# A change to a kernel

A Trainium2 kernel in Tile for eight cores. Each change is traced through the code before it is run; then its result is given, and at the end why.

## The inputs

From the reference program:

~~~python
D_MODEL = 2048
BATCH = 1
SEQ = 512
DEPTH = 1
MIX_WIDTH = D_MODEL
CONV_CH = MIX_WIDTH // 2
CONV_GROUPS = 8
CONV_K = 31
GDN_HEAD_DIM = 128
GDN_V_HEADS = (MIX_WIDTH // 2) // GDN_HEAD_DIM
GDN_QK_HEADS = GDN_V_HEADS // 2
GDN_K_WIDTH = GDN_QK_HEADS * GDN_HEAD_DIM
GDN_V_WIDTH = GDN_V_HEADS * GDN_HEAD_DIM
SHORT_CONV_K = 4
CHUNK = 64
D_FF = ((8 * D_MODEL // 3 + 255) // 256) * 256
FFN_CONV_K = 3
EPS = 1e-6
IN_WIDTH = 2 * CONV_CH + 2 * GDN_K_WIDTH + 2 * GDN_V_WIDTH + 2 * GDN_V_HEADS
kernel_name = "hymba_style_conformer_conv_gated_deltanet_convffn"
_drawn_inputs = setup_float32
def setup_float32(seed: int = 0) -> dict:
    key = jax.random.key(0)
    ks = jax.random.split(key, 24)
    L = DEPTH
    def nrm(k, shape, scale):
        return jax.random.normal(k, shape, jnp.float32) * scale
    dt = jnp.exp(jax.random.uniform(ks[10], (L, GDN_V_HEADS), jnp.float32,
                                    np.log(1e-3).astype(np.float32), np.log(1e-1).astype(np.float32)))
    return {
        "x": nrm(ks[0], (BATCH, SEQ, D_MODEL), 1.0),
        "mix_norm_g": 1.0 + nrm(ks[1], (L, D_MODEL), 0.02),
        "w_in": nrm(ks[2], (L, D_MODEL, IN_WIDTH), D_MODEL ** -0.5),
        "conv_dw_w": nrm(ks[3], (L, CONV_K, CONV_CH), CONV_K ** -0.5),
        "conv_dw_b": nrm(ks[4], (L, CONV_CH), 0.02),
        "conv_ln_g": 1.0 + nrm(ks[5], (L, CONV_CH), 0.02),
        "conv_ln_b": nrm(ks[6], (L, CONV_CH), 0.02),
        "conv_pw_w": nrm(ks[7], (L, CONV_CH, CONV_CH), CONV_CH ** -0.5),
        "conv_pw_b": nrm(ks[8], (L, CONV_CH), 0.02),
        "gdn_conv_w": nrm(ks[9], (L, SHORT_CONV_K, 2 * GDN_K_WIDTH + GDN_V_WIDTH), SHORT_CONV_K ** -0.5),
        "gdn_a_log": jnp.log(jax.random.uniform(ks[11], (L, GDN_V_HEADS), jnp.float32, 1.0, 16.0)),
        "gdn_dt_bias": dt + jnp.log(-jnp.expm1(-dt)),
        "gdn_norm_g": 1.0 + nrm(ks[12], (L, GDN_HEAD_DIM), 0.02),
        "w_out": nrm(ks[13], (L, MIX_WIDTH, D_MODEL), MIX_WIDTH ** -0.5),
        "ffn_norm_g": 1.0 + nrm(ks[14], (L, D_MODEL), 0.02),
        "w_up": nrm(ks[15], (L, D_MODEL, 2 * D_FF), D_MODEL ** -0.5),
        "ffn_conv_w": nrm(ks[16], (L, FFN_CONV_K, D_FF), FFN_CONV_K ** -0.5),
        "ffn_conv_b": nrm(ks[17], (L, D_FF), 0.02),
        "w_down": nrm(ks[18], (L, D_FF, D_MODEL), D_FF ** -0.5),
        "final_norm_g": 1.0 + nrm(ks[19], (D_MODEL,), 0.02),
    }
def setup_float32(seed=0):
    import zlib
    import numpy as np
    out = dict(_drawn_inputs(seed))
    spreads = {}
    factors = {'mix_norm_g': 3.407,
     'conv_dw_b': 19.443,
     'conv_ln_g': 44.416,
     'conv_ln_b': 52.816,
     'conv_pw_b': 35.264,
     'gdn_norm_g': 7.378,
     'ffn_norm_g': 11.71,
     'ffn_conv_b': 16.857,
     'final_norm_g': 8.491}
    for name, (base, spread) in spreads.items():
        noise = np.random.default_rng([zlib.crc32(name.encode()), seed]).standard_normal(out[name].shape)
        drawn = base * np.exp(spread * noise) if base else spread * noise
        out[name] = __import__('jax').numpy.asarray(drawn.astype(out[name].dtype))
    for name, factor in factors.items():
        out[name] = (out[name] * factor).astype(out[name].dtype)
    return out
def setup_inputs():
    return {k: jnp.asarray(v).astype(jnp.bfloat16) for k, v in setup_float32(0).items()}
~~~

## The kernel

This version passes the check below. Parts that the changes do not touch are left out, as marked.

~~~python
from concourse import mybir
import concourse.bass as bass
BF = mybir.dt.bfloat16
F32 = mybir.dt.float32
I32 = mybir.dt.int32
ALU = mybir.AluOpType
ACTF = mybir.ActivationFunctionType
GRP = [list(range(8))]
EPS = 1e-6
AX8 = ("core_a", "core_b", "hbm")
def input_shard_spec():
    return {
        "ffn_norm_g": (None, AX8),
        "conv_dw_w": (None, None, AX8),
        "conv_dw_b": (None, AX8),
        "conv_ln_g": (None, AX8),
        "conv_ln_b": (None, AX8),
        "conv_pw_w": (None, None, AX8),
        "conv_pw_b": (None, AX8),
        "w_out": (None, None, AX8),
        "ffn_conv_w": (None, None, AX8),
        "ffn_conv_b": (None, AX8),
        "w_down": (None, AX8, None),
    }
def kernel(tc, ins, outs):
    nc = tc.nc
    out = outs[0]
    PE, DVE, ACT, POOL, SP = nc.tensor, nc.vector, nc.scalar, nc.gpsimd, nc.sync
    with tc.sbuf_pool(name="keep", bufs=1) as kp, tc.psum_pool(name="ps", bufs=1) as pp:
        mix_cm = tc.sbuf_pool(name="mix", bufs=1)
        mp = mix_cm.__enter__()
        def T(shape, dt=BF, name=None, pool=None, tag=None, bufs=None):
            kw = {}
            if tag is not None:
                kw["tag"] = tag
            if bufs is not None:
                kw["bufs"] = bufs
            return (pool or mp).tile(shape, dt, name=name, **kw)
        def PS(shape, dt=F32, name=None, tag="ps", bufs=4):
            return pp.tile(shape, dt, name=name, tag=tag, bufs=bufs)
        def sync_dep(inst, on, why):
            tc.add_manual_dep(inst.ins, on.ins.name, mybir.DependencyInfo(mybir.DependencyClass.Sync, mybir.DependencyReason.DATA),
                              reason=why)
        win = ins["w_in"][0]
        x2 = [T([128, 4, 2, 512], name=f"x{i}", tag=f"x{i}") for i in range(2)]
        xsrc = ins["x"][0].rearrange("(t p) (c d) -> p t c d", p=128, c=4)
        wkq = T([128, 16, 2, 128], name="wkq", tag="w0")
        wba = T([128, 16, 16], name="wba")
        prm1 = T([16, 128], name="prm1")
        prma = T([12, 128], name="prma")
        prmc = T([31, 128], name="prmc")
        prmb = T([5, 128], name="prmb")
        prm3 = T([26, 128], name="prm3")
        alog = T([128, 2, 8], name="alog")
        ii = T([128, 128], I32, name="ii")
        jj = T([128, 128], I32, name="jj")
        epst = T([128, 1], F32, name="epst", pool=kp)
        onesb = T([128, 512], name="onesb", pool=kp)
        gw = ins["gdn_conv_w"][0]
        def xs(t, c):
            return x2[c // 2][:, t, c % 2, :]
        def ld_w(dst, off, rows=slice(0, 2048)):
            return SP.dma_start(out=dst, in_=win[rows, off].rearrange("(k p) c -> p k c", p=128))
        def rsqrt(dst, src, scale):
            n = dst.shape[0]
            ACT.activation(dst, src, ACTF.Ln, scale=scale, bias=epst[0:n])
            ACT.activation(dst, dst, ACTF.Exp, scale=-0.5)
        xg = T([128, 16, 512], name="xg")
        ss = T([128, 4, 4], F32, name="ss")
        with tc.manual_schedule():
            ACT.dma_start(out=prm1[:], in_=ins["mix_norm_g"][0].rearrange("(r c) -> r c", c=128))
            ACT.preload_act_table_set("natural_log_exp_and_others")
            POOL.iota(ii[:], [[1, 128]], base=0, channel_multiplier=0)
            POOL.iota(jj[:], [[0, 128]], base=0, channel_multiplier=1)
            SP.dma_start(out=x2[0][:, :, 0, :], in_=xsrc[:, :, 0, :])
            pid = SP.partition_id()
            hp = pid // 2
            for c in range(4):
                if c:
                    SP.dma_start(out=x2[c // 2][:, :, c % 2, :], in_=xsrc[:, :, c, :])
                rows = slice(c * 512, (c + 1) * 512)
                ld_w(wkq[:, 4 * c:4 * c + 4, 0, :], bass.ds(hp * 128 + 2560, 128), rows)
                ld_w(wkq[:, 4 * c:4 * c + 4, 1, :], bass.ds(hp * 128 + 2048, 128), rows)
            SP.dma_start(out=wba[:], in_=win[:, 5120:5136].rearrange("(k p) c -> p k c", p=128))
            wag = T([128, 16, 2, 128], name="wag", tag="w1")
            ld_w(wag[:, :, 1, :], bass.ds(pid * 128 + 1024, 128))
            ld_w(wag[:, :, 0, :], bass.ds(pid * 128, 128))
            pidg = POOL.partition_id()
            hpg = pidg // 2
            POOL.dma_start(out=prma[0:4, :], in_=gw[:, bass.ds(hpg * 128 + 512, 128)])
            POOL.dma_start(out=prma[4:8, :], in_=gw[:, bass.ds(hpg * 128, 128)])
            POOL.dma_start(out=prma[8:12, :], in_=gw[:, bass.ds(pidg * 128 + 1024, 128)])
            POOL.dma_start(out=prmc[:], in_=ins["conv_dw_w"][0])
            POOL.dma_start(out=alog[:, 0, :], in_=ins["gdn_a_log"][:, :].to_broadcast([128, 8]))
            POOL.dma_start(out=alog[:, 1, :], in_=ins["gdn_dt_bias"][:, :].to_broadcast([128, 8]))
            for i, nm in enumerate(["conv_dw_b", "conv_ln_g", "conv_ln_b", "conv_pw_b", "gdn_norm_g"]):
                POOL.dma_start(out=prmb[i:i + 1, :], in_=ins[nm][:, :])
            DVE.memset(onesb[:], 1.0)
            DVE.memset(epst[:], EPS)
            iif = T([128, 128], name="iif")
            jjf = T([128, 128], name="jjf")
            DVE.tensor_copy(iif[:], ii[:])
            DVE.tensor_copy(jjf[:], jj[:])
            identb = T([128, 128], name="identb", pool=kp)
            DVE.tensor_tensor(identb[:], iif[:], jjf[:], ALU.is_equal)
            pwarm = PS([128, 512], name="pwarm")
            for i in range(6):
                PE.matmul(pwarm[:], onesb[:, 0:128], onesb[:], start=True, stop=True)
            pst = PS([128, 16], BF, name="pst")
            PE.transpose(pst[:], prm1[:], identb[0:16, 0:16])
            gmix = T([128, 16], F32, name="gmix")
            ACT.copy(gmix[:], pst[:])
            identf = T([128, 128], F32, name="identf", pool=kp)
            DVE.tensor_tensor(identf[:], iif[:], jjf[:], ALU.is_equal)
            onesf = T([128, 128], F32, name="onesf", pool=kp)
            DVE.memset(onesf[:], 1.0)
            uf = T([128, 128], F32, name="uf")
            DVE.tensor_tensor(uf[:], iif[:], jjf[:], ALU.is_ge)
            minc = T([128, 128], name="minc")
            DVE.tensor_tensor(minc[:], iif[:], jjf[:], ALU.is_ge)
            mstr = T([128, 128], name="mstr")
            DVE.tensor_tensor(mstr[:], jjf[:], iif[:], ALU.is_gt)
            xo = T([128, 128], I32, name="xo")
            DVE.tensor_tensor(xo[:], ii[:], jj[:], ALU.bitwise_xor)
            yl = T([128, 128], name="yl")
            DVE.tensor_tensor(yl[:], xo[:], mstr[:], ALU.mult)
            cmat = T([128, 128], name="cmat")
            onesm = T([128, 128], name="onesm")
            lmask = T([128, 7, 128], name="lmask")
            tmpm = T([128, 4, 128], name="tmpm", tag="A1")
            def lm(ls):
                for l in ls:
                    DVE.tensor_scalar(tmpm[:, l % 4, :], yl[:], float(1 << l), -1.0, ALU.is_ge, ALU.mult)
                for l in ls:
                    DVE.scalar_tensor_tensor(lmask[:, l, :], yl[:], float(2 << l), tmpm[:, l % 4, :], ALU.is_lt, ALU.mult)
            def squares(c):
                for t in range(4):
                    if t % 2 == 0:
                        junk = T([128, 512], name=f"junk{c}{t}", tag="SQ", bufs=2)
                        DVE.scalar_tensor_tensor(junk[:], xs(t, c), 1.0, xs(t, c), ALU.mult, ALU.mult, accum_out=ss[:, t, c:c + 1])
                    else:
                        junk = T([128, 512], name=f"junk{c}{t}", tag="SG", bufs=2)
                        ACT.activation(junk[:], xs(t, c), ACTF.Square, accum_out=ss[:, t, c:c + 1])
            sst = T([128, 4], F32, name="sst")
            rst = T([128, 4], F32, name="rst")
            rsb = T([128, 512], F32, name="rsb")
            psr = PS([128, 512], name="psr", tag="acc")
            dgt = T([128, 4, 128], F32, name="dgt", tag="f32", bufs=5)
            def row_rstd():
                DVE.tensor_reduce(sst[:], ss[:], mybir.AxisListType.X, ALU.add)
                rsqrt(rst[:], sst[:], 1.0 / 2048)
                for c in range(4):
                    DVE.tensor_scalar(dgt[:, c, :], identf[:], rst[:, c:c + 1], None, ALU.mult)
            def row_bcast():
                for c in range(4):
                    PE.matmul(psr[:, c * 128:(c + 1) * 128], onesf[:], dgt[:, c, :], start=True, stop=True)
            psk = PS([128, 512], name="psk", tag="acc")
            psq = PS([128, 512], name="psq", tag="acc")
            dgs = T([128, 12, 128], name="dgs")
            for c in range(4):
                for kk in range(4):
                    k = 4 * c + kk
                    px = PS([128, 4, 128], BF, name=f"px{k}")
                    for t in range(4):
                        PE.transpose(px[:, t, :], xs(t, c)[:, kk * 128:(kk + 1) * 128], identb[:])
                    xv = xg[:, k, :].rearrange("p (t f) -> p t f", t=4)
                    if k % 2 == 0:
                        DVE.tensor_scalar(xv, px[:], gmix[:, k:k + 1], None, ALU.mult)
                    else:
                        ACT.activation(xv, px[:], ACTF.Copy, scale=gmix[:, k:k + 1])
                if c < 3:
                    squares(c)
                if c == 2:
                    squares(3)
                if c == 3:
                    row_rstd()
                for kk in range(4):
                    k = 4 * c + kk
                    PE.matmul(psk[:], wkq[:, k, 0, :], xg[:, k, :], start=(k == 0), stop=(k == 15))
                    PE.matmul(psq[:], wkq[:, k, 1, :], xg[:, k, :], start=(k == 0), stop=(k == 15))
                if c == 0:
                    lm((0, 1, 2, 3))
                    DVE.tensor_scalar(cmat[:], identf[:], -1.0 / 128, None, ALU.add)
                    DVE.memset(onesm[:], 1.0 / 128)
                if c == 1:
                    psta = PS([128, 12], BF, name="psta")
                    PE.transpose(psta[:], prma[:], identb[0:12, 0:12])
                    prmA = T([128, 12], F32, name="prmA")
                    DVE.tensor_copy(prmA[:], psta[:])
                    for i in range(4):
                        DVE.tensor_scalar(dgs[:, i, :], identb[:], prmA[:, i:i + 1], None, ALU.mult)
                if c == 2:
                    pstc = PS([128, 31], BF, name="pstc")
                    PE.transpose(pstc[:], prmc[:], identb[0:31, 0:31])
                    prmC = T([128, 31], F32, name="prmC")
                    ACT.copy(prmC[:], pstc[:])
            row_bcast()
            for i in range(4, 8):
                DVE.tensor_scalar(dgs[:, i, :], identb[:], prmA[:, i:i + 1], None, ALU.mult)
            dgw = T([128, 31, 128], name="dgw", tag="x0")
            for i in range(31):
                POOL.tensor_scalar(dgw[:, i, :], cmat[:], prmC[:, i:i + 1], None, ALU.mult)
        wvz = T([128, 16, 2, 128], name="wvz", tag="w2")
        ld_w(wvz[:, :, 0, :], bass.ds(pid * 128 + 3072, 128))
        ld_w(wvz[:, :, 1, :], bass.ds(pid * 128 + 4096, 128))
        wpw = T([128, 8, 128], name="wpw")
        SP.dma_start(out=wpw[:], in_=ins["conv_pw_w"][0].rearrange("(k p) c -> p k c", p=128))
        xr = T([128, 4, 256], name="xr")
        SP.dma_start(out=xr[:], in_=ins["x"][0, :, bass.ds(pid * 256, 256)].rearrange("(t p) c -> p t c", p=128))
        POOL.memset(prm3[:], 0.0)
        SP.dma_start(out=prm3[0:2, :], in_=ins["ffn_norm_g"][0].rearrange("(r c) -> r c", c=128))
        for w in range(3):
            SP.dma_start(out=prm3[2 + 5 * w:7 + 5 * w, :],
                         in_=ins["ffn_conv_w"][0, w, 0:640].rearrange("(r c) -> r c", c=128))
        SP.dma_start(out=prm3[17:22, :], in_=ins["ffn_conv_b"][0, 0:640].rearrange("(r c) -> r c", c=128))
        SP.dma_start(out=prm3[22:25, 0:64], in_=ins["ffn_conv_w"][0, :, 640:704])
        SP.dma_start(out=prm3[25:26, 0:64], in_=ins["ffn_conv_b"][:, 640:704])
        g8 = T([8, 256], name="g8")
        SP.dma_start(out=g8[:], in_=ins["final_norm_g"][:].rearrange("(q f) -> q f", q=8))
        chain = []
        wup = T([128, 16, 2, 704], name="wup", pool=kp)
        wupt = T([128, 16, 2, 64], name="wupt", pool=kp)
        for k in range(0, 16, 2):
            rows = slice(k * 128, (k + 2) * 128)
            for s in range(2):
                d = SP.dma_start(out=wup[:, k:k + 2, s, :],
                                 in_=ins["w_up"][0, rows, bass.ds(pid * 704 + 5632 * s, 704)].rearrange(
                                     "(k p) c -> p k c", p=128))
                if len(chain) > 1:
                    sync_dep(d, chain[-2], "few loads in flight, so that exchanges do not queue behind them")
                chain.append(d)
        wo = [T([128, 8, 256], name=f"wo{i}", pool=kp, tag=f"xgh1{i}") for i in range(2)]
        def load_wo():
            for i in range(2):
                SP.dma_start(out=wo[1 - i][:], in_=ins["w_out"][0, 1024 - 1024 * i:2048 - 1024 * i, :].rearrange(
                    "(k p) c -> p k c", p=128))
        ENG = {mybir.EngineType.PE, mybir.EngineType.Activation, mybir.EngineType.DVE}
        man = tc.manual_schedule(engines=ENG)
        man.__enter__()
        def clampy(src, nm, n=512):
            y = T([128, n], name=f"y{nm}", tag="YC", bufs=2)
            DVE.tensor_scalar(y[:], src, -43.0, None, ALU.max)
            return y
        def sig1(y, nm, n=512):
            e = T([128, n], F32, name=f"e{nm}", tag="f32", bufs=5)
            ACT.activation(e[:], y[:], ACTF.Exp, scale=-1.0)
            return e
        def sig2(e):
            ACT.activation(e[:], e[:], ACTF.Ln, bias=1.0)
        def sig3(e, nm, n=512):
            g = T([128, n], name=f"g{nm}", tag="SG", bufs=2)
            ACT.activation(g[:], e[:], ACTF.Exp, scale=-1.0)
            return g
        def sigm(y, nm, n=512):
            e = sig1(y, nm, n)
            sig2(e)
            return sig3(e, nm, n)
        def scaled(psrc, nm):
            buf = T([128, 515], name=f"cb{nm}")
            DVE.memset(buf[:, 0:3], 0.0)
            DVE.tensor_tensor(buf[:, 3:515], psrc[:], rsb[:], ALU.mult)
            return buf
        def short_conv(buf, d0, nm, t0=0, n=512):
            pc = PS([128, n], name=f"pc{nm}")
            for j in range(4):
                PE.matmul(pc[:], dgs[:, d0 + j, :], buf[:, t0 + j:t0 + j + n], start=(j == 0), stop=(j == 3))
            return pc
        class Proj:
            def __init__(self, w, s, nm, tk=slice(0, 512)):
                self.w, self.s, self.nm, self.tk, self.p = w, s, nm, tk, None
            def go(self, k0, k1):
                if self.p is None:
                    self.p = PS([128, self.tk.stop - self.tk.start], name=f"pj{self.nm}", tag="acc")
                for k in range(k0, k1):
                    PE.matmul(self.p[:], self.w[:, k, self.s, :], xg[:, k, self.tk], start=(k == 0), stop=(k == 15))
        pg, pa = Proj(wag, 1, "g"), Proj(wag, 0, "a")
        pv = Proj(wvz, 0, "v")
        pz = [Proj(wvz, 1, f"z{h}", slice(256 * h, 256 * h + 256)) for h in range(2)]
# ... lines 279 to 294 left out
        yy = T([128, 2, 4], F32, name="yy")
        DVE.tensor_scalar(yy[:, 0, :], as_[:], al[:, 1:2], None, ALU.add)
        DVE.tensor_scalar(yy[:, 1, :], bs[:], -1.0, None, ALU.mult)
        ya = T([128, 2, 4], F32, name="ya")
# ... lines 299 to 309 left out
        sp = T([128, 2, 4], F32, name="sp")
        DVE.scalar_tensor_tensor(sp[:], yy[:], 0.0, yl2[:], ALU.max, ALU.add)
        gg = T([128, 4], F32, name="gg")
        DVE.tensor_scalar(gg[:], sp[:, 0, :], ea[:], -1.0, ALU.mult, ALU.mult)
# ... lines 314 to 358 left out
        nl = T([128, 7, 4, 128], name="nl", tag="x1")
        idb2 = identb[:].unsqueeze(1).to_broadcast([128, 2, 128])
        ptt = PS([128, 4, 128], BF, name="ptt")
        tn = [T([128, 2, 128], name=f"tn0{h}", tag=f"tn{h}", bufs=2) for h in range(2)]
        tt = [T([128, 2, 128], name=f"tt0{h}", tag=f"tt{h}", bufs=2) for h in range(2)]
        def level_mask(l, h):
            cs = slice(2 * h, 2 * h + 2)
            (DVE if l < 2 else POOL).tensor_tensor(nl[:, l, cs], lb[:, cs], lmask[:, l, :].unsqueeze(1).to_broadcast([128, 2, 128]), ALU.mult)
        for h in range(2):
# ... lines 368 to 372 left out
            level_mask(0, h)
            DVE.tensor_tensor(tn[h][:], nl[:, 0, cs], idb2, ALU.add)
        for h in range(2):
            cs = slice(2 * h, 2 * h + 2)
            for c in range(2):
                PE.transpose(ptt[:, 2 * h + c, :], tn[h][:, c, :], identb[:])
            pv.go(6 + 2 * h, 8 + 2 * h)
            ACT.copy(tt[h][:], ptt[:, cs])
# ... lines 381 to 383 left out
        def later(fn, cost=0.0):
            fill.append((cost, fn))
        def F(us):
            while fill and us > 0:
                cost, fn = fill.pop(0)
                fn()
                us -= cost
            while fill and fill[0][0] == 0.0:
                fill.pop(0)[1]()
        def mm(pj, k0, k1):
            for k in range(k0, k1):
                later(lambda k=k: pj.go(k, k + 1), 0.263 * (pj.tk.stop - pj.tk.start) / 512)
        V = {}
        def sig_steps(key, y, n=512):
            def a():
                V["e" + key] = sig1(y(), key, n)
            def b():
                sig2(V["e" + key])
            def c():
                V["g" + key] = sig3(V["e" + key], key, n)
            return a, b, c
        def ag_in():
            V["ag"] = T([128, 512], name="ag", tag="A2")
            DVE.tensor_tensor(V["ag"][:], pg.p[:], rsb[:], ALU.mult)
            V["yag"] = clampy(V["ag"][:], "a")
        def ub_in():
            av = T([128, 512], name="av", tag="A1")
            DVE.tensor_tensor(av[:], pa.p[:], rsb[:], ALU.mult)
            ub = T([128, 542], name="ub")
            DVE.memset(ub[:, 0:30], 0.0)
            DVE.tensor_tensor(ub[:, 30:542], V["ga"][:], av[:], ALU.mult)
            V["ub"] = ub
        def facs():
            fac = T([128, 4, 4], F32, name="fac")
            DVE.tensor_copy(fac[:, 0, :], lnb[:])
            DVE.tensor_copy(fac[:, 3, :], pgr[:, :, 127])
            DVE.tensor_tensor(fac[:, 1, :], lnb[:], gc[:], ALU.add)
            DVE.tensor_tensor(fac[:, 2, :], fac[:, 3, :], gc[:], ALU.subtract)
            V["ef"] = T([128, 4, 4], F32, name="ef")
            ACT.activation(V["ef"][:], fac[:], ACTF.Exp)
            V["dmn"] = T([128, 4, 128], F32, name="dmn", tag="dmn")
            DVE.tensor_scalar(V["dmn"][:], dif[:], 0.0, None, ALU.min)
        def eg_():
            V["eg"] = T([128, 4, 128], name="eg")
            ACT.activation(V["eg"][:], pgr[:], ACTF.Exp)
        def dT_():
            V["dT"] = T([128, 4, 128], name="dT")
            ACT.activation(V["dT"][:], V["dmn"][:], ACTF.Exp)
            DVE.tensor_tensor(V["dT"][:], V["dT"][:], minc[:].unsqueeze(1).to_broadcast([128, 4, 128]), ALU.mult)
        def dgs_v():
            for i in range(8, 12):
                DVE.tensor_scalar(dgs[:, i, :], identb[:], prmA[:, i:i + 1], None, ALU.mult)
        prm = T([128, 5], F32, name="prm")
        cb = T([128, 1], F32, name="cb")
        def col(i):
            return prm[:, i:i + 1]
        def conv_par():
            pstb = PS([128, 5], BF, name="pstb")
            PE.transpose(pstb[:], prmb[:], identb[0:5, 0:5])
            DVE.tensor_copy(prm[:], pstb[:])
            dwb = T([128, 1], name="dwb")
            DVE.tensor_copy(dwb[:], pstb[:, 0:1])
            V["dwb"] = dwb
        def conv_par2():
            dwb = V["dwb"]
            pcb = PS([128, 1], name="pcb")
            PE.matmul(pcb[:], cmat[:], dwb[:], start=True, stop=True)
            DVE.tensor_copy(cb[:], pcb[:])
        pus = {}
        def conv_mm(h, j):
            if j == 0:
                pus[h] = PS([128, 256], name=f"pu{h}", tag="acc")
            PE.matmul(pus[h][:], dgw[:, j, :], V["ub"][:, j + 256 * h:j + 256 * h + 256], start=(j == 0), stop=(j == 30))
        def gather(dst, src, stream, pat="R p f -> S p R f"):
            with tc.collective(replica_groups=GRP, shared_outs=[dst], sems=1, stream=stream) as cc:
                inc = cc.remote_dma_broadcast_einops(dst, src, remote_sem=cc.sems[0], repeat=pat)
                cc.wait_inc(cc.sems[0], inc, acquire=[dst])
# ... lines 461 to 463 left out
        def tail(h):
            W = {}
            def s1():
                W["sq"] = T([128, 256], name=f"sqc{h}", tag="SQ", bufs=2)
                ACT.activation(W["sq"][:], pus[h][:], ACTF.Square, bias=cb[:])
            def s2():
                pvr = PS([128, 256], name=f"pvr{h}")
                PE.matmul(pvr[:], onesm[:], W["sq"][:], start=True, stop=True)
                W["rl"] = T([128, 256], F32, name=f"rl{h}", tag="f32", bufs=5)
                rsqrt(W["rl"][:], pvr[:], 1.0)
            def s3(mid=None):
                un = T([128, 256], F32, name=f"un{h}", tag="f32", bufs=5)
                DVE.scalar_tensor_tensor(un[:], pus[h][:], cb[:], W["rl"][:], ALU.add, ALU.mult)
                if mid:
                    mid()
                DVE.tensor_scalar(un[:], un[:], col(1), col(2), ALU.mult, ALU.add)
                W["un"] = un
                W["y"] = clampy(un[:], f"u{h}", 256)
            def s4(*mids):
                e = sig1(W["y"], f"u{h}", 256)
                if mids:
                    mids[0]()
                sig2(e)
                if mids:
                    mids[1]()
                W["g"] = sig3(e, f"u{h}", 256)
            def s5():
                um = T([128, 256], name=f"umine{h}")
                DVE.tensor_tensor(um[:], W["un"][:], W["g"][:], ALU.mult)
                gather(uall[:, :, h * 256:(h + 1) * 256], um[:], f"u{h}")
            return s1, s2, s3, s4, s5
        pps = {}
        def pointwise(h, k0=0, k1=8):
            tk = slice(h * 256, (h + 1) * 256)
            if k0 == 0:
                pps[h] = PS([128, 256], name=f"pp{h}", tag="acc")
            pp_ = pps[h]
            for k in range(k0, k1):
                PE.matmul(pp_[:], wpw[:, k, :], uall[:, k, tk], start=(k == 0), stop=(k == 7))
            if k1 < 8:
                return
            am = T([128, 256], name=f"amine{h}")
            ACT.activation(am[:], pp_[:], ACTF.Identity, bias=col(3))
            gather(aall[:, :, tk], am[:], f"a{h}")
        def kt():
            pkt = PS([128, 4, 128], BF, name="pkt")
            for c in range(4):
                PE.transpose(pkt[:, c, :], kn[:, c, :], identb[:])
            kT = T([128, 4, 128], name="kT", tag="YC", bufs=2)
            ACT.copy(kT[:], pkt[:])
            V["kbg"] = T([128, 4, 128], name="kbg")
            V["kd"] = T([128, 4, 128], name="kd")
            for nm, i in (("kbg", 1), ("kd", 2)):
                POOL.tensor_tensor(V[nm][:], kT[:], V["ef"][:, i, :].unsqueeze(2).to_broadcast([128, 4, 128]), ALU.mult)
        def v1():
            V["vb0"] = scaled(pv.p, "v")
        def v2():
            V["pcv"] = short_conv(V["vb0"], 8, "v")
            V["yv"] = clampy(V["pcv"][:], "v")
        def v4():
            pvt = PS([128, 4, 128], BF, name="pvt")
            for c in range(4):
                PE.transpose(pvt[:, c, :], V["vs"][:, c * 128:(c + 1) * 128], identb[:])
            V["vb"] = T([128, 4, 128], name="vb")
            for c in range(4):
                DVE.tensor_scalar(V["vb"][:, c, :], pvt[:, c, :], V["ef"][:, 0, c:c + 1], None, ALU.mult)
        def q2():
            V["pcq"] = short_conv(qb, 4, "q")
            V["yq"] = clampy(V["pcq"][:], "q")
        def v3():
            V["vs"] = T([128, 512], name="sv")
            DVE.tensor_tensor(V["vs"][:], V["pcv"][:], V["gv"][:], ALU.mult)
        def q3():
            V["qs"] = T([128, 512], name="sq")
            DVE.tensor_tensor(V["qs"][:], V["pcq"][:], V["gq"][:], ALU.mult)
            V["sqq"] = T([128, 512], name="sqq", tag="SQ", bufs=2)
            DVE.tensor_tensor(V["sqq"][:], V["qs"][:], V["qs"][:], ALU.mult)
        def q4():
            pn = PS([128, 512], name="pnq")
            PE.matmul(pn[:], onesb[:, 0:128], V["sqq"][:], start=True, stop=True)
            r = T([128, 512], F32, name="rq", tag="f32", bufs=5)
            rsqrt(r[:], pn[:], 1.0)
            V["qn"] = T([128, 4, 128], name="qn")
            DVE.scalar_tensor_tensor(V["qn"][:].rearrange("p c f -> p (c f)"), V["qs"][:], 128.0 ** -0.5, r[:], ALU.mult, ALU.mult)
        def q5():
            pqk = PS([128, 4, 128], name="pqk")
            for c in range(4):
                PE.matmul(pqk[:, c, :], kn[:, c, :], V["qn"][:, c, :], start=True, stop=True)
            V["qk"] = T([128, 4, 128], name="qk")
            DVE.tensor_tensor(V["qk"][:], pqk[:], V["dT"][:], ALU.mult)
            V["qg"] = T([128, 4, 128], name="qg")
            POOL.tensor_tensor(V["qg"][:], V["qn"][:], V["eg"][:], ALU.mult)
        zs = T([128, 512], name="zs")
        def z1(h):
            tk = slice(h * 256, h * 256 + 256)
            V[f"zz{h}"] = T([128, 256], name=f"zz{h}", tag=f"A{2 - h}")
            DVE.tensor_tensor(V[f"zz{h}"][:], pz[h].p[:], rsb[:, tk], ALU.mult)
            V[f"yz{h}"] = clampy(V[f"zz{h}"][:], f"z{h}", 256)
        z3 = [sig_steps(f"z{h}", lambda h=h: V[f"yz{h}"], 256) for h in range(2)]
        def z2(h):
            DVE.tensor_tensor(zs[:, h * 256:h * 256 + 256], V[f"zz{h}"][:], V[f"gz{h}"][:], ALU.mult)
        t0, t1 = tail(0), tail(1)
        def cm(h, j0, j1):
            for j in range(j0, j1):
                later(lambda j=j: conv_mm(h, j), 0.131)
        prf = T([128, 26], F32, name="prf", pool=kp)
        gfin = T([128, 256], name="gfin", pool=kp)
        bsum = T([128, 128], F32, name="bsum", pool=kp)
        def ffn_par():
            pst3 = PS([128, 26], BF, name="pst3")
            PE.transpose(pst3[:], prm3[:], identb[0:26, 0:26])
            DVE.tensor_copy(prf[:], pst3[:])
        def ffn_sel():
            selq = T([128, 128], name="selq")
            xm = T([128, 128], I32, name="xm", tag="YC", bufs=2)
            DVE.tensor_scalar(xm[:], ii[:], 7, None, ALU.bitwise_and)
            DVE.tensor_tensor(selq[:], xm[:], jj[:], ALU.is_equal)
            DVE.tensor_scalar(bsum[:], xo[:], 8.0, None, ALU.is_lt)
            V["selq"] = selq
        def ffn_par2():
            selq = V["selq"]
            pgf = PS([128, 256], name="pgf")
            PE.matmul(pgf[:], selq[0:8, :], g8[:], start=True, stop=True)
            ACT.copy(gfin[:], pgf[:])
        x1g, ssr, xres, p1s, xbs = [], [], [], {}, []
        def wo_1(h, m, k0, k1):
            tk = slice(h * 256, (h + 1) * 256)
            w, src = (wo[1], oall) if h == 0 else (wo[0], aall)
            if k0 < 0:
                p1s[h, m] = PS([128, 256], name=f"p1{h}{m}", tag="acc")
                for t in range(2):
                    PE.matmul(p1s[h, m][:, t * 128:(t + 1) * 128], xr[:, 2 * h + t, m * 128:(m + 1) * 128], identb[:],
                              start=(t == 0), stop=False, skip_group_check=True)
            for k in range(max(k0, 0), k1):
                PE.matmul(p1s[h, m][:], w[:, k, m * 128:(m + 1) * 128], src[:, k, tk], start=False, stop=False,
                          skip_group_check=True)
        def send(dst, src, stream, pat):
            with tc.collective(replica_groups=GRP, shared_outs=[dst], sems=1, stream=stream) as cc:
                inc = cc.remote_dma_broadcast_einops(dst, src, remote_sem=cc.sems[0], repeat=pat)
                cc.wait_inc(cc.sems[0], inc, acquire=[dst])
        def wo_2(h):
            tk = slice(h * 256, (h + 1) * 256)
            w, src = (wo[0], aall) if h == 0 else (wo[1], oall)
            xb = T([128, 2, 256], name=f"xb{h}", pool=kp)
            xgm = T([128, 2, 256], name=f"xgm{h}", pool=kp)
            sqx = T([128, 2, 256], name=f"sqx{h}", tag="SQ", bufs=2)
            xgh = [T([128, 8, 256], name=f"xgh{h}{m}", pool=kp, tag=f"xgh{h}{m}") for m in range(2)]
            ssm = T([1, 256], F32, name=f"ssm{h}", pool=kp)
            ssh = T([8, 256], F32, name=f"ssh{h}", pool=kp)
            pss = PS([1, 256], name=f"pss{h}")
            xbs.append(xb)
            x1g.append(xgh)
            ssr.append(ssh)
            for m in range(2):
                p1 = p1s[h, m]
                for k in range(8):
                    PE.matmul(p1[:], w[:, k, m * 128:(m + 1) * 128], src[:, k, tk], start=False,
                              stop=(k == 7), skip_group_check=True)
                if m == 0:
                    DVE.tensor_scalar(xgm[:, m, :], p1[:], prf[:, m:m + 1], None, ALU.mult)
                else:
                    ACT.activation(xgm[:, m, :], p1[:], ACTF.Copy, scale=prf[:, m:m + 1])
                send(xgh[m][:], xgm[:, m, :], f"x{h}{m}", "R p t -> S p R t")
            for m in range(2):
                ACT.activation(sqx[:, m, :], p1s[h, m][:], ACTF.Square)
                V["gate"] = DVE.tensor_copy(xb[:, m, :], p1s[h, m][:])
            def rest():
                for m in range(2):
                    PE.matmul(pss[:], onesb[:, 0:1], sqx[:, m, :], start=(m == 0), stop=(m == 1))
                DVE.tensor_copy(ssm[:], pss[:])
                send(ssh[:], ssm[:], f"x{h}0", "R p t -> S (R p) t")
            return rest
        pgus = {}
        def up_mm(h, m, halves=(0, 1)):
            def xk(k):
                return x1g[h][k % 2][:, k // 2, :]
            ks = list(range(0, 16, 2)) + list(range(1, 16, 2))
            if m < 5:
                if (h, m) not in pgus:
                    pgus[h, m] = PS([128, 2, 256], name=f"pgu{h}{m}", tag="acc")
                pgu = pgus[h, m]
                for half in halves:
                    for s in range(2):
                        for k in ks[8 * half:8 * half + 8]:
                            PE.matmul(pgu[:, s, :], wup[:, k, s, m * 128:m * 128 + 128], xk(k),
                                      start=(s == 0 and k == 0), stop=(k == 15), skip_group_check=True)
            else:
                pgu = PS([128, 256], name=f"pgu{h}{m}", tag="acc")
                for k in ks:
                    PE.matmul(pgu[:], wupt[:, k].rearrange("p s f -> p (s f)"), xk(k), start=(k == 0), stop=(k == 15))
            pgus[(h, m)] = pgu
        def put(*items):
            for it in items:
                if callable(it):
                    later(it)
                elif callable(it[0]):
                    later(*it)
                elif it[0] is conv_in:
                    cm(*it[1:])
                else:
                    mm(*it)
        conv_in = object()
        a3, q3s, v3s = (sig_steps("a", lambda: V["yag"]), sig_steps("q", lambda: V["yq"]), sig_steps("v", lambda: V["yv"]))
        CV = conv_in
        put((q2, 1.05), ag_in, (pv, 10, 14), facs, (pv, 14, 16), v1, a3[0], dgs_v, (pa, 0, 2), (conv_par, 0.1), a3[1], eg_,
            lambda: lm((4, 5, 6)), (pa, 2, 4), (conv_par2, 0.05), a3[2], q3s[0], (pa, 4, 8), q3s[1], (v2, 1.05), v3s[0],
            (pa, 8, 12), q3s[2], (pa, 12, 16), v3s[1], ub_in, q3, v3s[2], (kt, 0.27), (pz[0], 0, 8), v3, (q4, 0.27), (pz[0], 8, 12), (CV, 0, 0, 8), dT_,
            (v4, 0.27), (CV, 0, 8, 20), load_wo)
        for l in range(1, 7):
            m2, tn2, tt2 = [], [], []
            for h in range(2):
                pm = PS([128, 2, 128], name=f"pm{l}{h}")
                for c in range(2):
                    PE.matmul(pm[:, c, :], nl[:, l, 2 * h + c, :], tt[h][:, c, :], start=True, stop=True)
                m = T([128, 2, 128], name=f"m2{l}{h}", tag=f"m2{h}", bufs=2)
                ACT.copy(m[:], pm[:])
                m2.append(m)
            if l < 6:
                for h in range(2):
                    level_mask(l + 1, h)
            F(0.8)
            for h in range(2):
                p = PS([128, 2, 128], name=f"pt{l}{h}")
                for c in range(2):
                    PE.matmul(p[:, c, :], tn[h][:, c, :], m2[h][:, c, :], start=True, stop=(h == 0))
                    if h == 1:
                        PE.matmul(p[:, c, :], identb[:], tt[h][:, c, :], start=False, stop=True)
                t_ = T([128, 2, 128], name=f"tt{l}{h}", tag=f"tt{h}", bufs=2)
                if h == 0:
                    DVE.tensor_tensor(t_[:], p[:], tt[h][:], ALU.add)
                else:
                    ACT.copy(t_[:], p[:])
                tt2.append(t_)
                if l < 6:
                    p = PS([128, 2, 128], name=f"pq{l}{h}")
                    for c in range(2):
                        PE.matmul(p[:, c, :], m2[h][:, c, :], tn[h][:, c, :], start=True, stop=True)
                    t_ = T([128, 2, 128], name=f"tn{l}{h}", tag=f"tn{h}", bufs=2)
                    DVE.tensor_tensor(t_[:], p[:], tn[h][:], ALU.add)
                    tn2.append(t_)
            F(0.6)
            tt = tt2
            tn = tn2
        def tts(c):
            return tt[c // 2][:, c % 2, :]
        F(1000.0)
        man2 = tc.manual_schedule(engines=ENG)
        man2.__enter__()
        ef, kbg, kd, vb = (V[n] for n in ("ef", "kbg", "kd", "vb"))
        def conv1(j0, j1):
            for j in range(j0, j1):
                conv_mm(1, j)
        for j in range(20, 31):
            conv_mm(0, j)
        t0[0]()
        pw_ = PS([128, 4, 128], name="pw_")
        for c in range(1, 3):
            PE.matmul(pw_[:, c, :], tts(c), kbg[:, c, :], start=True, stop=True)
        pwT = PS([128, 4, 128], name="pwT")
        for c in range(1, 4):
            PE.matmul(pwT[:, c, :], kbg[:, c, :], tts(c), start=True, stop=True)
        pu2 = PS([128, 4, 128], name="pu2")
        uu = T([128, 4, 128], name="uu")
        for c in range(3):
            PE.matmul(pu2[:, c, :], tts(c), vb[:, c, :], start=True, stop=True)
        q5()
        qk, qg = V["qk"], V["qg"]
        wt = T([128, 4, 128], name="wt")
        ACT.copy(wt[:, 1:3], pw_[:, 1:3])
        ACT.copy(uu[:, 0:3], pu2[:, 0:3])
# ... lines 734 to 741 left out
        for c in range(1, 3):
            DVE.scalar_tensor_tensor(aT[:, c, :], identf[:], ef[:, 3, c:c + 1], pA[:, c, :], ALU.mult, ALU.subtract)
        st = T([128, 4, 128], name="st")
        pvn = [PS([128, 2, 128], name=f"pvn{h}") for h in range(2)]
        po = [PS([128, 2, 128], name=f"po{h}") for h in range(2)]
        vn = [T([128, 2, 128], name=f"vn{h}") for h in range(2)]
        def vnew(c):
            PE.matmul(pvn[c // 2][:, c % 2, :], tts(c), vb[:, c, :], start=True, stop=(c == 0))
            if c > 0:
                PE.matmul(pvn[c // 2][:, c % 2, :], nwT[:, c, :], st[:, c, :], start=False, stop=True)
        def outp(c):
            PE.matmul(po[c // 2][:, c % 2, :], vn[c // 2][:, c % 2, :], qk[:, c, :], start=True, stop=(c == 0))
            if c > 0:
                PE.matmul(po[c // 2][:, c % 2, :], st[:, c, :], qg[:, c, :], start=False, stop=True)
        O = [{}, {}]
        def nrm_a(h):
            O[h]["sq"] = T([128, 256], name=f"osq{h}", tag="SQ", bufs=2)
            ACT.activation(O[h]["sq"][:], po[h][:].rearrange("p c f -> p (c f)"), ACTF.Square)
        def nrm_b(h):
            O[h]["pos"] = PS([128, 256], name=f"pos{h}")
            PE.matmul(O[h]["pos"][:], onesm[:], O[h]["sq"][:], start=True, stop=True)
        def nrm_c1(h):
            O[h]["ro"] = T([128, 256], F32, name=f"ro{h}", tag="f32", bufs=5)
            ACT.activation(O[h]["ro"][:], O[h]["pos"][:], ACTF.Ln, bias=epst[:])
        def nrm_c2(h):
            ACT.activation(O[h]["ro"][:], O[h]["ro"][:], ACTF.Exp, scale=-0.5)
        def nrm_c(h):
            nrm_c1(h)
            nrm_c2(h)
        def nrm_d(h):
            tk = slice(h * 256, (h + 1) * 256)
            rz = T([128, 256], F32, name=f"rz{h}", tag="f32", bufs=5)
            DVE.scalar_tensor_tensor(rz[:], O[h]["ro"][:], col(4), zs[:, tk], ALU.mult, ALU.mult)
            om = T([128, 256], name=f"omine{h}")
            DVE.tensor_tensor(om[:], po[h][:].rearrange("p c f -> p (c f)"), rz[:], ALU.mult)
            gather(oall[:, :, tk], om[:], f"o{h}")
        def state(c):
            pS = PS([128, 128], name=f"pS{c}")
            PE.matmul(pS[:], kd[:, c, :], uu[:, c, :], start=True, stop=(c == 0))
            if c > 0:
                PE.matmul(pS[:], aT[:, c, :], st[:, c, :], start=False, stop=True)
            DVE.tensor_copy(st[:, c + 1, :], pS[:])
        conv1(0, 3)
        state(0)
        vnew(0)
        pz[0].go(14, 16)
        conv1(3, 4)
        state(1)
        vnew(1)
        ACT.copy(vn[0][:], pvn[0][:])
        def mid():
            conv1(4, 8)
            state(2)
        t0[2](mid)
        outp(0)
        outp(1)
        nrm_a(0)
        conv1(8, 12)
        nrm_b(0)
        z1(0)
        t0[3]()
        nrm_c(0)
        t0[4]()
        conv1(12, 16)
        vnew(2)
        vnew(3)
        ACT.copy(vn[1][:], pvn[1][:])
        z3[0][0]()
        z3[0][1]()
        z3[0][2]()
        z2(0)
        nrm_d(0)
        conv1(16, 31)
        pz[1].go(0, 8)
        pointwise(0)
        t1[0]()
        t1[1]()
        ffn_par()
        ffn_sel()
        wo_1(0, 0, -1, 0)
        outp(2)
        outp(3)
        nrm_a(1)
        pz[1].go(8, 11)
        ffn_par2()
        wo_1(0, 1, -1, 0)
        nrm_b(1)
        nrm_c(1)
        pz[1].go(11, 13)
        t1[2]()
        t1[3]()
        t1[4]()
        wo_1(0, 0, 0, 8)
        wo_1(0, 1, 0, 8)
        rest0 = wo_2(0)
        pz[1].go(13, 16)
        z1(1)
        for f in z3[1]:
            f()
        pointwise(1)
        rest0()
        z2(1)
        nrm_d(1)
        up_mm(0, 0)
        wo_1(1, 0, -1, 8)
        wo_1(1, 1, -1, 8)
        wo_2(1)()
        man2.__exit__(None, None, None)
        mix_cm.__exit__(None, None, None)
        late_cm = tc.sbuf_pool(name="late", bufs=1, reuse_waits="tile")
        lp = late_cm.__enter__()
        act = T([128, 6, 512], name="act", pool=lp)
        gus = [T([128, 2, 514], name=f"gu{m}", pool=lp) for m in range(6)]
        for m in range(6):
            DVE.memset(gus[m][:, 0, 0:2], 0.0)
        DVE.memset(act[64:128, 5, :], 0.0)
        rs2 = []
        def rstd2(h):
            pr2 = PS([128, 256], name=f"pr2{h}")
            PE.matmul(pr2[:], onesf[0:8, :], ssr[h][:], start=True, stop=True)
            r2 = T([128, 256], F32, name=f"r2{h}", pool=lp)
            rsqrt(r2[:], pr2[:], 1.0 / 2048)
            rs2.append(r2)
        def up(h, m):
            if (h, m) not in pgus:
                up_mm(h, m)
            up_a(h, m)
            up_b(h, m)
        acts = {}
        def up_a(h, m):
            M = 128 if m < 5 else 64
            gu = gus[m]
            o = h * 256
            pgu = pgus[(h, m)]
            if m == 0:
                rstd2(h)
            if m < 5:
                DVE.tensor_tensor(gu[:, :, 2 + o:258 + o], pgu[:], rs2[h][:].unsqueeze(1).to_broadcast([128, 2, 256]), ALU.mult)
            else:
                for s in range(2):
# ... lines 882 to 890 left out
            c2 = T([128, 256], name=f"c2{h}{m}", pool=lp, tag="c2", bufs=2)
            DVE.tensor_scalar(c1[0:M], gu[0:M, 0, o:o + 256], ws[0], bb, ALU.mult, ALU.add)
            DVE.scalar_tensor_tensor(c2[0:M], gu[0:M, 0, o + 1:o + 257], ws[1], c1[0:M], ALU.mult, ALU.add)
            c3 = T([128, 256], name=f"c3{h}{m}", pool=lp, tag="c3", bufs=2)
            DVE.scalar_tensor_tensor(c3[0:M], gu[0:M, 0, o + 2:o + 258], ws[2], c2[0:M], ALU.mult, ALU.add)
            e = T([128, 256], F32, name=f"fe{h}{m}", pool=lp, tag="fe", bufs=2)
            c5 = T([128, 256], name=f"c5{h}{m}", pool=lp, tag="c5", bufs=2)
# ... lines 898 to 905 left out
        def up_b(h, m):
            M = 128 if m < 5 else 64
            sl, c4 = acts[h, m]
            DVE.tensor_tensor(act[0:M, m, h * 256:h * 256 + 256], sl[0:M], c4[0:M], ALU.mult)
# ... lines 910 to 929 left out
        def down(t):
            down_mm(t)
            reduce_rows(t)
        def reduce_rows(t):
            part = parts[t]
            red = T([128, 256], name=f"red{t}", pool=lp)
            with tc.collective(replica_groups=GRP, shared_outs=[red[:]], shared_ins=[part[:]], sems=1, stream=f"s{t}") as cc:
                inc = cc.remote_dma_broadcast_einops(red[:], part[:], remote_sem=cc.sems[0],
                                                     reduce="R (S j) (q f) -> S (j q) f", sizes=dict(q=8), op=ALU.add)
                cc.wait_inc(cc.sems[0], inc, acquire=[red[:]], acquire_for_writing=[part[:]])
            rows[t] = red
        def swap(t):
            r8 = T([128, 8, 256], name=f"r8{t}", pool=lp)
            part = parts[t]
            with tc.collective(replica_groups=GRP, shared_outs=[r8[:]], sems=1, stream=f"s{t}") as cc:
                inc = cc.remote_dma_broadcast_einops(r8[:], part[:], remote_sem=cc.sems[0],
                                                     rearrange="R (S j) (q f) -> S (j q) R f", sizes=dict(q=8))
                cc.wait_inc(cc.sems[0], inc, acquire=[r8[:]])
            rows[t] = r8
        def fin_a(t):
            sy = T([128, 1], F32, name=f"sy{t}", pool=lp, tag="sy", bufs=2)
            jk = T([128, 256], name=f"jk{t}", pool=lp, tag="jk", bufs=2)
            if t < 3:
                y = T([128, 256], F32, name=f"y{t}", pool=lp, tag="y", bufs=2)
                DVE.tensor_tensor(y[:], rows[t][:], xres[t // 2][:, t % 2, :], ALU.add)
            else:
                y = PS([128, 256], name=f"y{t}", tag="acc")
                PE.matmul(y[:], identb[:], xres[t // 2][:, t % 2, :], start=True, stop=False)
                for r_ in range(8):
                    PE.matmul(y[:], identb[:], rows[t][:, r_, :], start=False, stop=(r_ == 7))
            ACT.activation(jk[:], y[:], ACTF.Square, accum_out=sy[:])
            O2[t] = [y, sy]
        def fin_b(t):
            pf = PS([128, 1], name=f"pf{t}")
            PE.matmul(pf[:], bsum[:], O2[t][1][:], start=True, stop=True)
            rf = T([128, 1], F32, name=f"rf{t}", pool=lp, tag="rf", bufs=2)
            rsqrt(rf[:], pf[:], 1.0 / 2048)
            yg = T([128, 256], F32, name=f"yg{t}", pool=lp, tag="yg", bufs=2)
            DVE.tensor_tensor(yg[:], O2[t][0][:], gfin[:], ALU.mult)
            O2[t] = yg, rf
# ... lines 970 to 982 left out
        def final(t):
            fin_a(t)
            fin_b(t)
            fin_c(t)
# ... lines 987 to 990 left out
        tc.add_manual_dep(wt_i.ins, V["gate"].ins.name, mybir.DependencyInfo(mybir.DependencyClass.NoSync, mybir.DependencyReason.DATA),
                          reason="its load comes late")
        for h in range(2):
            xb = xbs[h]
            pxt = PS([128, 2, 256], BF, name=f"pxt{h}")
            for t in range(2):
                for m in range(2):
                    PE.transpose(pxt[:, t, m * 128:(m + 1) * 128], xb[:, m, t * 128:(t + 1) * 128], identb[:])
            xrow = T([128, 2, 256], name=f"xrow{h}", pool=kp)
            gate = ACT.copy(xrow[:], pxt[:])
# ... lines 1001 to 1061 left out
~~~

## The check

Each version is built for the chip and then run in the instruction-level simulator with its race detector on. The run must end, and the outputs must be finite and agree with the reference within bounds. A version can fail by a data race, a semaphore race, a deadlock, NaN or inf, wrong values, a read of memory that it has not written, or a refusal by the build. The simulator fills memory that was never written with NaN and refuses most reads of bytes that still belong to an earlier tile. Tile gives a tile its slot at its first write; tiles of one tag take their slots in the order in which the code first writes them, while other ready work may be reordered; a deadlock over slots is found when the kernel is built.

## Change 1, to the kernel above

~~~diff
--- before.py
+++ after.py
@@ -97,6 +97,8 @@
                 POOL.dma_start(out=prmb[i:i + 1, :], in_=ins[nm][:, :])
             DVE.memset(onesb[:], 1.0)
             DVE.memset(epst[:], EPS)
+            onesm = T([128, 128], name="onesm")
+            DVE.memset(onesm[:], 1.0 / 128)
             iif = T([128, 128], name="iif")
             jjf = T([128, 128], name="jjf")
             DVE.tensor_copy(iif[:], ii[:])
@@ -125,7 +127,6 @@
             yl = T([128, 128], name="yl")
             DVE.tensor_tensor(yl[:], xo[:], mstr[:], ALU.mult)
             cmat = T([128, 128], name="cmat")
-            onesm = T([128, 128], name="onesm")
             lmask = T([128, 7, 128], name="lmask")
             tmpm = T([128, 4, 128], name="tmpm", tag="A1")
             def lm(ls):
@@ -154,6 +155,7 @@
             def row_bcast():
                 for c in range(4):
                     PE.matmul(psr[:, c * 128:(c + 1) * 128], onesf[:], dgt[:, c, :], start=True, stop=True)
+            lm((0, 1, 2))
             psk = PS([128, 512], name="psk", tag="acc")
             psq = PS([128, 512], name="psq", tag="acc")
             dgs = T([128, 12, 128], name="dgs")
@@ -178,24 +180,19 @@
                     k = 4 * c + kk
                     PE.matmul(psk[:], wkq[:, k, 0, :], xg[:, k, :], start=(k == 0), stop=(k == 15))
                     PE.matmul(psq[:], wkq[:, k, 1, :], xg[:, k, :], start=(k == 0), stop=(k == 15))
-                if c == 0:
-                    lm((0, 1, 2, 3))
-                    DVE.tensor_scalar(cmat[:], identf[:], -1.0 / 128, None, ALU.add)
-                    DVE.memset(onesm[:], 1.0 / 128)
                 if c == 1:
                     psta = PS([128, 12], BF, name="psta")
                     PE.transpose(psta[:], prma[:], identb[0:12, 0:12])
                     prmA = T([128, 12], F32, name="prmA")
                     DVE.tensor_copy(prmA[:], psta[:])
-                    for i in range(4):
-                        DVE.tensor_scalar(dgs[:, i, :], identb[:], prmA[:, i:i + 1], None, ALU.mult)
                 if c == 2:
                     pstc = PS([128, 31], BF, name="pstc")
                     PE.transpose(pstc[:], prmc[:], identb[0:31, 0:31])
                     prmC = T([128, 31], F32, name="prmC")
                     ACT.copy(prmC[:], pstc[:])
             row_bcast()
-            for i in range(4, 8):
+            DVE.tensor_scalar(cmat[:], identf[:], -1.0 / 128, None, ALU.add)
+            for i in range(8):
                 DVE.tensor_scalar(dgs[:, i, :], identb[:], prmA[:, i:i + 1], None, ALU.mult)
             dgw = T([128, 31, 128], name="dgw", tag="x0")
             for i in range(31):
@@ -666,7 +663,7 @@
         a3, q3s, v3s = (sig_steps("a", lambda: V["yag"]), sig_steps("q", lambda: V["yq"]), sig_steps("v", lambda: V["yv"]))
         CV = conv_in
         put((q2, 1.05), ag_in, (pv, 10, 14), facs, (pv, 14, 16), v1, a3[0], dgs_v, (pa, 0, 2), (conv_par, 0.1), a3[1], eg_,
-            lambda: lm((4, 5, 6)), (pa, 2, 4), (conv_par2, 0.05), a3[2], q3s[0], (pa, 4, 8), q3s[1], (v2, 1.05), v3s[0],
+            lambda: lm((3, 4, 5, 6)), (pa, 2, 4), (conv_par2, 0.05), a3[2], q3s[0], (pa, 4, 8), q3s[1], (v2, 1.05), v3s[0],
             (pa, 8, 12), q3s[2], (pa, 12, 16), v3s[1], ub_in, q3, v3s[2], (kt, 0.27), (pz[0], 0, 8), v3, (q4, 0.27), (pz[0], 8, 12), (CV, 0, 0, 8), dT_,
             (v4, 0.27), (CV, 0, 8, 20), load_wo)
         for l in range(1, 7):
@@ -812,9 +809,9 @@
         z2(0)
         nrm_d(0)
         conv1(16, 31)
+        t1[0]()
         pz[1].go(0, 8)
         pointwise(0)
-        t1[0]()
         t1[1]()
         ffn_par()
         ffn_sel()
~~~

### Trace

1. The diff, hunk by hunk.
 - Hunk 1: `onesm` (SBUF, pool `mix`, [128,128] bf16) is created and memset right after `epst`, on DVE.
 - Hunk 2: the old `onesm` tile line goes.
 - Hunk 3: `lm((0, 1, 2))` is added before `psk`. It writes `tmpm` (tag `A1`) and `lmask[:, 0..2]`.
 - Hunk 4: the c == 0 block goes, with `lm((0, 1, 2, 3))`, the `cmat` write and the old memset. The c == 1 writes of `dgs[:, 0..3]` go. After `row_bcast()` come the `cmat` write and a loop `for i in range(8)` over `dgs`.
 - Hunk 5: the queued `lm((4, 5, 6))` becomes `lm((3, 4, 5, 6))`.
 - Hunk 6: `t1[0]()` moves ahead of `pz[1].go(0, 8)` and `pointwise(0)`. It touches `sqc1` (tag `SQ`, 2 slots) and reads `pus[1]` in PSUM.

2. `onesm`. Its readers are `PE.matmul(pvr[:], onesm[:], ...)` in the tail and the matmul in `nrm_b`, both far later in the text. The write `DVE.memset(onesm[:], 1.0 / 128)` now comes earlier, under the same name. It is a bf16 SBUF memset on DVE, unchanged in form, and Tile adds the semaphore to PE. Size and pool are unchanged. This hunk leaves every reader behind its writer.

3. `cmat` and `dgs`. Are they written before the first read?
 - `cmat` is read first by `POOL.tensor_scalar(dgw[:, i, :], cmat[:], ...)`, whose loop follows the new write `DVE.tensor_scalar(cmat[:], identf[:], -1.0 / 128, None, ALU.add)`. `conv_par2` reads it later still.
 - `dgs[:, 0..3]` are needed by `short_conv`, which is defined only after this manual block, so no call can precede the loop over 8.
 - `prmA` is filled at c == 1, ahead of that loop.
 - `identf` is written before the c loop, so its move is harmless.
 The waits that left with the removed blocks were for these same tiles, and the moved instructions get them again.

4. `lm((0, 1, 2))` at its new place. `yl` is written by `DVE.tensor_tensor(yl[:], xo[:], mstr[:], ALU.mult)` before it. For l = 0, 1, 2 the `tmpm` rows are l % 4 = 0, 1, 2, each written by the first loop and read by the second. `lmask` gets its slot here, with rows 0, 1 and 2 written and rows 3 to 6 not written.

5. `lm((3, 4, 5, 6))`: rows of `tmpm` are 3, 0, 1, 2, all distinct, so no value is overwritten between the two loops. Tag `A1` is next taken by `av` in `ub_in`, which stands later in the queue than the `lm` item, so the order of first writes on `A1` is kept. The temporary buffer is sound. What remains is when row 3 of `lmask` is first read.

6. Who reads `lmask[:, 3, :]`, and when? `level_mask(l, h)` multiplies `lb[:, cs]` by `lmask[:, l, :]`, on POOL for l of 2 and above. The loop is `for l in range(1, 7)` and calls `level_mask(l + 1, h)` if l < 6, before `F(0.8)`. So row 2 is read in trip l = 1, row 3 in trip l = 2, row 4 in trip l = 3. The printed fill mechanism runs queued work only in `F`, so which trip pops `lm((3, 4, 5, 6))` must be counted.

7. The queue in order, with costs:
 - `q2` 1.05, `ag_in` 0;
 - `pv` 10 to 13, 0.263 each;
 - `facs` 0;
 - `pv` 14 and 15, 0.263 each;
 - `v1`, `a3[0]`, `dgs_v`, all 0;
 - `pa` 0 and 1, 0.263 each;
 - `conv_par` 0.1;
 - `a3[1]`, `eg_`, then the `lm` item, all 0.
 `put` follows the left-out lines 381 to 383, so none of these items is in the queue before it.

8. Trip l = 1.
 - `level_mask(2, 0)` and `level_mask(2, 1)` read row 2, which step 4 wrote.
 - `F(0.8)`: `q2` is popped, us = -0.25. The second while pops `ag_in`. The head is `pv` 10, at 0.263, so it stops.
 - `F(0.6)`: `pv` 10 leaves 0.337, `pv` 11 leaves 0.074, `pv` 12 leaves -0.189. The head is `pv` 13, not zero, so it stops.
 After trip 1 the `lm` item is still queued.

9. Trip l = 2, top. `level_mask(3, 0)` and `level_mask(3, 1)` are issued now and read `lmask[:, 3, :]`. Has any printed line written row 3 at this point? The only writers of `lmask` are calls of `lm`: `lm((0, 1, 2))` and the queued one. The queued one has not run, so row 3 has no writer ahead of this read in the code's order.

10. Continuing trip 2 to find the writer.
 - `F(0.8)`: `pv` 13 leaves 0.537, `facs` runs, `pv` 14 leaves 0.274, `pv` 15 leaves 0.011, the three zero items run, `pa` 0 leaves -0.252.
 - `F(0.6)`: `pa` 1 leaves 0.337, `conv_par` leaves 0.237, `a3[1]` and `eg_` run, then the `lm` item.
 So rows 3 to 6 are written at the end of trip 2, in time for row 4 in trip l = 3. That agrees with the earlier `lm((4, 5, 6))`, whose first row was needed exactly there. Row 3 is one trip late.

11. Could the scheduler repair this by running the DVE write first? Tile derives its dependencies from the order in which instructions are traced. The read in step 9 is traced first, so the later write becomes a write after a read and waits for POOL. The read sees the old contents on every schedule. There is no data race, since the two accesses are ordered, only in the wrong direction.

12. What the old contents are. `lmask` is a tile of its own tag in `mix`, one buffer, taken early. Its tag is its own, so no earlier tile of `mix` has written its bytes. Row 3 was never written, so it holds the NaN fill. `nl[:, 3, cs]` = `lb` times NaN is NaN in all four chunks.

13. Onward: in trip l = 3, `PE.matmul(pm[:, c, :], nl[:, l, 2 * h + c, :], ...)` takes `nl` row 3, so `m2` and the `tt` and `tn` products are NaN. `tts(c)` feeds `pw_`, `pwT`, `pu2` and `vnew`, and then `oall` and the result.

14. Hunk 6, briefly. `t1[0]` reads `pus[1]` after `conv1(16, 31)` has finished its group with j = 30. Neither `pz[1].go` nor `pointwise(0)` uses tag `SQ`, so the order there stays `sqc0`, `osq0`, `sqc1`, `osq1`. `pus[1]` stays live until `t1[2]` as before, and the `acc` tiles are first written in the same order. `ACT.activation` from PSUM to SBUF with a column bias is unchanged. No fault arises here.

15. Weighing: one fault, certain on every schedule, is the POOL read of `lmask[:, 3, :]` in trip l = 2 before its only writer. Its cause is a read of unwritten bytes, which could also be named as such. No earlier tile has written these bytes, though, so no refusal over an earlier tile applies, and the NaN fill is what the machine gives back. The forecast is NaN on the way, first in `nl[:, 3]`, with an unwritten-memory report as the nearest alternative.

Verdict before the run: it produces NaN or inf (chance of passing: 3 in 100).

### Result

The version read memory that it had not written, or went out of bounds.

~~~text
concourse.bass_interp.WorkerFailure: Worker process crashed during simulation: 1 (exit code 1), 2 (exit code 1), 3 (exit code 1), 4 (exit code 1), 5 (exit code 1), 6 (exit code 1), 7 (exit code 1), 8 (exit code 1)
Worker 1 raised RuntimeError: Attempt to read data for sbuf tensor lmask_192 (id: 36) accessed memory that's uninitialized
(The other workers' errors are in this exception's `raised`, and on stderr.)
~~~

## Trying a fix

Step 9 found this fault: `lmask_192 (id: 36)` in worker 1's message is the `lmask` tile, whose row 3 `level_mask(3, 0)` reads unwritten. One repair writes row 3 before trip l = 2; the early `lm` call does so outside the queue.

~~~diff
--- before.py
+++ after.py
@@ -156,5 +156,5 @@
                 for c in range(4):
                     PE.matmul(psr[:, c * 128:(c + 1) * 128], onesf[:], dgt[:, c, :], start=True, stop=True)
-            lm((0, 1, 2))
+            lm((0, 1, 2, 3))
             psk = PS([128, 512], name="psk", tag="acc")
             psq = PS([128, 512], name="psq", tag="acc")
@@ -664,5 +664,5 @@
         CV = conv_in
         put((q2, 1.05), ag_in, (pv, 10, 14), facs, (pv, 14, 16), v1, a3[0], dgs_v, (pa, 0, 2), (conv_par, 0.1), a3[1], eg_,
-            lambda: lm((3, 4, 5, 6)), (pa, 2, 4), (conv_par2, 0.05), a3[2], q3s[0], (pa, 4, 8), q3s[1], (v2, 1.05), v3s[0],
+            lambda: lm((4, 5, 6)), (pa, 2, 4), (conv_par2, 0.05), a3[2], q3s[0], (pa, 4, 8), q3s[1], (v2, 1.05), v3s[0],
             (pa, 8, 12), q3s[2], (pa, 12, 16), v3s[1], ub_in, q3, v3s[2], (kt, 0.27), (pz[0], 0, 8), v3, (q4, 0.27), (pz[0], 8, 12), (CV, 0, 0, 8), dT_,
             (v4, 0.27), (CV, 0, 8, 20), load_wo)
~~~

Rows 0 to 3 are written before the c loop, and rows 4 to 6 at the end of trip l = 2, ahead of trip l = 3. The four early `tmpm` rows are 0 to 3, all distinct, and no tile grows. The moved `cmat`, `dgs`, `onesm` and `t1[0]` lines keep writers before readers. The remaining risk is a second fault, hidden so far by this stop, in the left-out lines. Chance of passing: 93 in 100.

The patched version passed the check.

The pass confirms that row 3 of `lmask` now has its writer before trip l = 2; no hunk was tested alone, and the patched version was not run on a chip. It cures the fault and adds no wait beyond the mask's own. It gives up row 3's place in the queue, while the other moves stay. A zero-cost `lm((3,))` at the head of `put` would also come in time.

## Why change 1 failed

The deciding rule is that a writer must be traced before the first read, since Tile takes dependencies from that order. The message names only the tile `lmask`; that the row is row 3 follows from the order of the code and the count of the queue. In the first kernel `lm((0, 1, 2, 3))` at c == 0 protected this read. A chip would be harmed too (not run): by the code, whatever bytes lay there would enter `nl[:, 3]` and then `tt` and `tn`.

The trace in hindsight. The place and cause were right, the symptom was not: the forecast was NaN, while the simulator stopped at the read itself. Steps 8 to 10 decided it, and their queue arithmetic recounts correctly. Step 15 is false in "the NaN fill is what the machine gives back": the run raised an error for uninitialized memory, which that step held only as the nearest alternative. Step 12's NaN product in `nl[:, 3, cs]` and step 13's spread through `tts(c)` were therefore not reached. The failing run does not test step 14's hunk, but the patched version keeps that move and passes.

To carry over. When writes move into a cost-driven fill queue, pop the queue by hand and check that each row's write is traced before its first read. A read of never-written bytes can stop the simulator at the read, before any NaN spreads.
